# A change to a kernel

A Trainium2 kernel in raw Bass. Each change is traced through the code before it is run; then its result is given, and at the end why.

## The inputs

From the reference program:

~~~python
D_MODEL = 1024
BATCH = 1
SEQ = 512
DEPTH = 2
N_MIXERS = 2
CHUNK = 128
GMLP_WIDTH = D_MODEL
GMLP_GROUPS = 8
GMLP_GROUP_DIM = GMLP_WIDTH // GMLP_GROUPS
RWKV_HEAD = 64
RWKV_HEADS = D_MODEL // RWKV_HEAD
DECAY_LORA = 64
AAA_LORA = 64
MV_LORA = 32
GATE_LORA = 160
D_FF = 4 * D_MODEL
N_A = (DEPTH + 1) // 2
N_B = DEPTH // 2
N_VRES = max(N_B - 1, 0)
ALPHA = (2.0 * DEPTH) ** 0.25
BETA = (8.0 * DEPTH) ** -0.25
LN_EPS = 1e-5
GN_EPS = 64e-5
kernel_name = 'hybrid_gmlp_rwkv7_deepnorm_trunk'
~~~

The reference program's inputs, by name, type and shape:

~~~text
x: float32 [1, 512, 1024]
ln1_g: float32 [2, 1024]
ln1_b: float32 [2, 1024]
ln2_g: float32 [2, 1024]
ln2_b: float32 [2, 1024]
ffn_w1: float32 [2, 1024, 4096]
ffn_w2: float32 [2, 4096, 1024]
gm_w_in: float32 [1, 1024, 2048]
gm_vn_g: float32 [1, 1024]
gm_vn_b: float32 [1, 1024]
gm_ws: float32 [1, 8, 128, 128]
gm_bs: float32 [1, 8, 128]
gm_w_out: float32 [1, 1024, 1024]
rw_mu: float32 [1, 6, 1024]
rw_w_rkv: float32 [1, 3, 1024, 1024]
rw_w0: float32 [1, 1024]
rw_w1: float32 [1, 1024, 64]
rw_w2: float32 [1, 64, 1024]
rw_a0: float32 [1, 1024]
rw_a1: float32 [1, 1024, 64]
rw_a2: float32 [1, 64, 1024]
rw_g1: float32 [1, 1024, 160]
rw_g2: float32 [1, 160, 1024]
rw_k_k: float32 [1, 1024]
rw_k_a: float32 [1, 1024]
rw_r_k: float32 [1, 16, 64]
rw_gn_g: float32 [1, 1024]
rw_gn_b: float32 [1, 1024]
rw_w_o: float32 [1, 1024, 1024]
rw_v0: float32 [0, 1024]
rw_v1: float32 [0, 1024, 32]
rw_v2: float32 [0, 32, 1024]
~~~

## The kernel

This version passes the check below. Parts that the changes do not touch are left out, as marked.

~~~python
import math
from contextlib import ExitStack
import concourse.bass as bass
from concourse import mybir
P = 128
SLOTS = 4
LN_EPS = 1e-5
GN_EPS = 64e-5
BASE = 8
LEVELS = (8, 16)
Q = 32
ALU = mybir.AluOpType
ACT = mybir.ActivationFunctionType
AX = mybir.AxisListType
# ... lines 15 to 23 left out
class Step:
    def __init__(self, i):
        self.i, self.t, self.half = i, i // 2, i % 2
    def nth(self, per_step, k):
        return self.i * per_step + k
    def loaded(self):
        return 16 * (self.t + 1)
def trunk(nc, x, ln1_g, ln1_b, ln2_g, ln2_b, ffn_w1, ffn_w2, gm_w_in, gm_vn_g, gm_vn_b, gm_ws, gm_bs,
          gm_w_out, rw_mu, rw_w_rkv, rw_w0, rw_w1, rw_w2, rw_a0, rw_a1, rw_a2, rw_g1, rw_g2, rw_k_k,
          rw_k_a, rw_r_k, rw_gn_g, rw_gn_b, rw_w_o, out):
    _, S, D = x.shape
# ... lines 35 to 38 left out
    HALF = D // 2
    HEADS, N = rw_r_k.shape[1:]
    LORA, GLORA = rw_w1.shape[2], rw_g1.shape[2]
    HH = HEADS // 2
    PAIRS = HH // 2
    DECAY = -math.exp(-0.5)
    MID = P // 2
    assert (S, D, HALF) == (512, 1024, 512) and GROUPS == KT and HH * N == HALF
# ... lines 47 to 61 left out
    first_slab, first_act, at, act_at = {}, {}, 0, 0
# ... lines 63 to 68 left out
    with ExitStack() as ctx:
        here = [(nc.sbuf_base + 31) // 32 * 32]
        def sb(name, shape, dtype=F32, at=None):
            size = 4
            for s in shape[1:]:
                size *= s
            where = here[0] if at is None else at
            if at is None:
                here[0] += (size + 31) // 32 * 32
            place[name] = where
            return nc.alloc_sbuf_tensor_at(name, shape, dtype, offset=where)
# ... lines 80 to 82 left out
        raw = sb("raw", [P, SLOTS, D])
        w_hi = sb("w_hi", [P, SLOTS, D], F32R)
        w_lo = sb("w_lo", [P, SLOTS, D], F32R)
        a_hi = sb("a_hi", [P, SLOTS, S], F32R)
        a_lo = sb("a_lo", [P, SLOTS, S], F32R)
        PAD = 8
        xT = sb("xT", [P, KT, PAD + S])
        x_tok = sb("x_tok", [P, TT, D])
        xT_hi = sb("xT_hi", [P, KT, S], F32R)
        xT_lo = sb("xT_lo", [P, KT, S], F32R)
        big = sb("big", [P, FT, S])
        gains = sb("gains", [P, 2, D])
        ident = sb("ident", [P, P])
        relu = sb("relu", [P, 2, S])
        stats = sb("stats", [P, 2, 6])
        mean_var = sb("mean_var", [P, 2])
        std = sb("std", [P, 1])
        rstd = sb("rstd", [P, 1])
        v_tok = sb("v_tok", [P, TT, D], at=place["big"])
        uT = sb("uT", [P, KT, S], at=place["big"] + 16384)
        gatedT = sb("gatedT", [P, KT, S], at=place["big"] + 32768)
        ws_in = sb("ws_in", [P, GROUPS, P], at=place["big"] + 49152)
        wsT = sb("wsT", [P, GROUPS, P], at=place["big"] + 53248)
        bs_all = sb("bs_all", [P, GROUPS, P], at=place["big"] + 57344)
        cursor = [0, 0]
        def over(name, shape):
# ... lines 109 to 113 left out
            return sb(name, shape, at=where)
        cursor[:] = place["big"] + (FT * S - 4 * D) * 4, place["gains"]
        k_k, k_a, r_k = (over(name, [P, D]) for name in ("k_k", "k_a", "r_k"))
        start = over("start", [P, 2, PAIRS, P])
# ... lines 118 to 142 left out
        late = over("late", [P, 2, 2, HALF])
        SIG, AA, KK, RR = range(4)
        GG, VV = range(2)
        tok_ar = over("tok_ar", [P, 2, HALF])
        tok_bk = over("tok_bk", [P, 3, 2, HALF])
        A_, R_, B_, K_ = range(4)
        turned4 = over("turned4", [P, 2, PAIRS, 4, P])
# ... lines 150 to 152 left out
        xs, yc, y_square, rk, bonus_v = (over(name, [P, HALF]) for name in ("xs", "yc", "y_square", "rk", "bonus_v"))
        cursor[:] = place["raw"] + D * 4, place["x_tok"]
        gram = over("gram", [P, 2, HH, 4, P])
# ... lines 156 to 164 left out
        cursor[0] = cursor[1] - TT * D * 4
        assert place["us"] + HALF * 4 <= cursor[0]
        y_tok = over("y_tok", [P, TT, D])
        yT = sb("yT", [P, KT, S], at=place["early"])
        gn = sb("gn", [P, 2, D], at=place["gains"])
        mu = sb("mu", [P, 6, KT])
        mu_rows = sb("mu_rows", [6 * KT, P])
        halves = sb("halves", [P, 2])
# ... lines 173 to 179 stand in the diff
        raw_in = [sem(f"raw_in{j}") for j in range(SLOTS)]
        w_hi_ready, w_lo_ready, slab_used = sem("w_hi_ready"), sem("w_lo_ready"), sem("slab_used")
        a_hi_ready, a_lo_ready = sem("a_hi_ready"), sem("a_lo_ready")
        tile_summed = sem("tile_summed")
        bank_read = sem("bank_read")
        squared = sem("squared")
        v_read = sem("v_read")
        x_in = [sem(f"x_in{t}") for t in range(TT)]
# ... lines 188 to 200 left out
        late_used = sem("late_used")
# ... lines 202 to 204 left out
        tok_ready, rk_ready, turned_summed, turned_ready = sem("tok_ready"), sem("rk_ready"), sem("turned_summed"), sem("turned_ready")
        gram_summed, gram_ready, base_ready = sem("gram_summed"), sem("gram_ready"), sem("base_ready")
# ... lines 207 to 219 left out
        prep_linked, end_linked, pool_linked, rk_scaled = (
            sem("prep_linked"), sem("end_linked"), sem("pool_linked"), sem("rk_scaled"))
        y_turned, yT_ready = [sem("y_turned0"), sem("y_turned1")], [sem("yT_ready0"), sem("yT_ready1")]
        STEPS = 2 * TT
        CUM, HALVES, X_BANK, U_BANK, Y_BANK, LEVEL, ROWS = 4, 5, 2, 3, 7, 0, 1
        GRAM = (2, 3, 5, 6)
        TURN_BANK = (0, 1, 4, 5, 6, 0, 1, 7)
        def quadrant(m):
# ... lines 228 to 234 stand in the diff
            def load(name, source, i, j):
                n0 = first_slab[name]
                if n0 + j >= SLOTS or not isinstance(i, int) or i > 0:
                    sp.wait_ge(w_lo_ready, i * SLOTS + (n0 + j - SLOTS + 1))
                dst = raw[:, j, :]
                if KIND[name] == "columns":
                    dst = dst.rearrange("p (k c) -> p k c", c=P)
                sp.dma_start(dst, source(i * SLOTS + j)).then_inc(raw_in[j], 16)
# ... lines 243 to 246 left out
            def load_late(t, half):
                sp.dma_start(late[:, half, :, :],
                             proj[4:6, t, :, half * HALF:(half + 1) * HALF].rearrange("u p n -> p u n")
                             ).then_inc(late_in[half], 16)
            for name, _, count, source in stream:
                if count == KT:
                    for i in range(count // SLOTS):
                        for j in range(SLOTS):
# ... lines 255 to 257 left out
                            if (name, i, j) == ("rw_out", 0, 1):
# ... lines 259 to 266 left out
                                for step in range(2, STEPS + 1):
                                    if step < STEPS:
# ... lines 269 to 271 left out
                                    if step > 2:
                                        sp.wait_ge(late_used, step - 2)
                                        load_late((step - 1) // 2, (step - 1) % 2)
                                sp.wait_ge(y_summed, STEPS - 1)
                            load(name, source, i, j)
                        if (name, i) == ("v", 0):
# ... lines 278 to 281 left out
                            for half, vector in enumerate((gm_vn_g, gm_vn_b)):
                                sp.dma_start(gains[:, half, :], vector.partition_broadcast(P).rearrange("p a n -> p (a n)")
                                             ).then_inc(gains_in, 16)
                        if (name, i) == ("key", 0):
# ... lines 286 to 291 left out
                            for g, vector in enumerate((rw_gn_g, rw_gn_b)):
# ... lines 293 to 319 left out
        def _(pool):
# ... lines 321 to 341 left out
            def then(instruction):
                pool.wait_ge(pool_done, done.inc(instruction))
            def keep(out, compare, pattern, base, by_partition):
                then(nc.gpsimd.affine_select(out=out, in_=out, compare_op=compare, fill=0.0, base=base,
                                             pattern=pattern, channel_multiplier=by_partition))
            then(nc.gpsimd.memset(keep_before[:], 1.0))
            keep(keep_before[:, 0, :], ALU.is_gt, [[1, P]], 0, -1)
            keep(keep_before[:, 1, :], ALU.is_ge, [[1, P]], 0, -1)
            then(nc.gpsimd.memset(keep_block[:], 1.0))
# ... lines 351 to 353 left out
            then(nc.gpsimd.memset(keep_near[:], 1.0))
# ... lines 355 to 358 left out
            for b, level in zip(LEVELS, keep_level):
                then(nc.gpsimd.memset(level[:], 0.0))
                for m in range(P // Q):
                    odd = level[quadrant(m), :].rearrange("p (m e c) -> p m e c", e=2, c=b)[:, :, 1, :]
                    then(nc.gpsimd.memset(odd, 1.0))
                    keep(odd, ALU.is_ge, [[-2 * b, Q // (2 * b)], [0, b]], 0, 1)
                    keep(odd, ALU.is_ge, [[2 * b, Q // (2 * b)], [0, b]], b - 1, -1)
            then(nc.gpsimd.memset(cumulate[0:MID, :], -DECAY))
            then(nc.gpsimd.memset(cumulate[MID:P, :], DECAY))
            keep(cumulate[0:MID, :], ALU.is_gt, [[-1, P]], 0, 1)
            keep(cumulate[MID:P, :], ALU.is_ge, [[1, P]], -MID, -1)
            then(nc.gpsimd.memset(halves[:], 0.0))
            then(nc.gpsimd.memset(halves[0:MID, 0:1], DECAY))
# ... lines 372 to 376 left out
            def level_of(q, level):
# ... lines 378 to 380 left out
                nc.gpsimd.tensor_tensor(level_m[level][:], diag[:],
                                        keep_level[level][:].unsqueeze(1).broadcast_to([P, HH, Q]), ALU.mult
# ... lines 383 to 391 left out
            def scale_k(n):
# ... lines 393 to 397 left out
                link(1, nc.gpsimd.tensor_tensor(k_gain[:], now[:, AA, :], gain, ALU.mult))
                link(2, nc.gpsimd.tensor_tensor(k_gain[:], k_gain[:], gain, ALU.subtract))
                pool.wait_ge(kk_scaled, n.nth(1, 1))
                link(3, nc.gpsimd.tensor_tensor(k_gain[:], k_gain[:], now[:, KK, :], ALU.mult))
                nc.gpsimd.tensor_tensor(now[:, KK, :], now[:, KK, :], k_gain[:], ALU.add).then_inc(k_ready, 1)
            def bonus_terms(n):
                half, col = n.half, slice(n.half * HALF, (n.half + 1) * HALF)
# ... lines 405 to 408 left out
                nc.gpsimd.tensor_tensor(rk[:], early[:, half, RR, :], early[:, half, KK, :], ALU.mult
                                        ).then_inc(rk_scaled, 1)
                pool.wait_ge(rk_scaled, n.nth(1, 1))
                nc.gpsimd.tensor_tensor(rk[:], rk[:], r_k[:, col], ALU.mult).then_inc(rk_ready, 1)
            def finish(s):
                half, col = s.half, slice(s.half * HALF, (s.half + 1) * HALF)
                def link(k, instruction):
                    instruction.then_inc(pool_linked, 1)
                    pool.wait_ge(pool_linked, s.nth(5, k))
                def heads(ap):
                    return ap.rearrange("p (h n) -> p h n", n=N)
                def per_head(k):
                    return small[:, k, :].unsqueeze(2).broadcast_to([P, HH, N])
# ... lines 422 to 428 stand in the diff
                link(4, nc.gpsimd.tensor_tensor(yc[:], yc[:], gn[:, 1, col], ALU.add))
# ... lines 430 to 450 stand in the diff
        def _(act):
            def load_gains(q, g, b):
                act.wait_ge(x_ready if q > 1 else v_ready, max(q - 1, 1) * TT)
                nc.scalar.dma_start(gains[:, 0, :], g.partition_broadcast(P).rearrange("p a n -> p (a n)")
                                    ).then_inc(gains_in, 16)
                nc.scalar.dma_start(gains[:, 1, :], b.partition_broadcast(P).rearrange("p a n -> p (a n)")
                                    ).then_inc(gains_in, 16)
# ... lines 458 to 584 left out
            def projected(u, t, function, weights=None):
# ... lines 586 to 592 left out
                nc.scalar.dma_start(proj[(SIG, AA, 4 + GG, KK, RR, 4 + VV)[u], t], stage[:, z % 2, :]).then_inc(stage_out[z % 2], 16)
# ... lines 594 to 596 left out
            def norm_of(n):
                act.wait_ge(ss_ready, n.nth(1, 1))
                nc.scalar.activation(small[:, NORM, :], small[:, SQ, :], ACT.Sqrt).then_inc(norm_ready, 1)
# ... lines 600 to 603 left out
            for u, function in enumerate((ACT.Sigmoid, ACT.Sigmoid, ACT.Copy)):
# ... lines 605 to 609 left out
            for u, name in enumerate(products):
# ... lines 611 to 618 left out
                if name == "value":
                    square_kk(Step(0))
                    norm_of(Step(0))
# ... lines 622 to 627 left out
                            left_operand(u + 1, 0)
                        act.wait_ge(slab_used, n0 + KT)
                    projected(3 + u, t, ACT.Copy)
            def decays_of(n):
                act.wait_ge(lx_ready, n.nth(1, 1))
                nc.scalar.activation(decays[:, n.i % 3], bank[HALVES][:, 0:2 * PAIRS].rearrange("p (a b) -> p a b", b=2),
                                     ACT.Exp).then_inc(exp_ready, 1)
                nc.scalar.activation(p_prev[:], p_prev[:], ACT.Exp).then_inc(exp_ready, 1)
# ... lines 636 to 642 stand in the diff
                for m in range(P // Q):
                    nc.scalar.activation(diag[quadrant(m), :, :], gram[quadrant(m), q.half, :, B_A, quadrant(m)], ACT.Copy
                                         ).then_inc(diag_ready, 1)
            TOP, BOTTOM = slice(0, MID), slice(MID, P)
            def copy_xa(s):
                act.wait_ge(x_summed, s.nth(1, 1))
                nc.scalar.activation(xs[TOP, :], bank[X_BANK][TOP, :], ACT.Copy).then_inc(chain_copied, 1)
            def copy_ua(s):
# ... lines 651 to 670 left out
            def square_y(s):
                act.wait_ge(yc_ready, s.nth(1, 1))
                nc.scalar.activation(y_square[:], yc[:], ACT.Square).then_inc(yq_ready, 1)
            def std_y(s):
                act.wait_ge(yvar_ready, s.nth(1, 1))
                nc.scalar.activation(small[:, YSTD, :], small[:, YVAR, :], ACT.Sqrt).then_inc(ystd_ready, 1)
            def turned_pairs(n):
                for p in range(PAIRS):
# ... lines 679 to 698 stand in the diff
                copy_left(q, 1)
                if n:
                    turned_pairs(n)
                copy_left(q, 2)
# ... lines 703 to 716 stand in the diff
                                     bank[TURN_BANK[2 * t + h]][:].rearrange("p (k t) -> p k t", t=P), ACT.Copy
                                     ).then_inc(yT_ready[h], 1)
            copy_xa(last_step)
            ahead(KT // SLOTS - 1, AHEAD, first_slab["value"])
            turned_y(0, 0)
            turned_y(0, 1)
            copy_ua(last_step)
            turned_y(1, 0)
            turned_y(1, 1)
            copy_xb(last_step)
            turned_y(2, 0)
            turned_y(2, 1)
            copy_ub(last_step)
            turned_y(3, 0)
            act.wait_ge(yT_ready[0], TT)
            act.wait_ge(y_summed, STEPS)
# ... lines 733 to 735 left out
            square_y(last_step)
            ahead(KT // SLOTS - 1, AHEAD + 1, first_slab["value"])
            left_y(1)
            std_y(last_step)
# ... lines 740 to 747 left out
            act.wait_ge(late_used, STEPS)
# ... lines 749 to 760 left out
        def _(dve):
            done = Tally(dve_done)
            def then(instruction):
                dve.wait_ge(dve_done, done.inc(instruction))
            then(nc.vector.memset(xT[:, :, 0:PAD], 0.0))
            then(nc.vector.memset(relu[:], 0.0))
# ... lines 767 to 781 left out
            def normalise(y, var_before, result, between=None):
# ... lines 783 to 785 left out
                then(nc.vector.bn_aggr(mean_var[:], stats[:].rearrange("p h s -> p (h s)")))
                nc.vector.tensor_scalar(mean_var[:, 1:2], mean_var[:, 1:2], LN_EPS, None, ALU.add
# ... lines 788 to 791 left out
                then(nc.vector.reciprocal(rstd[:], std[:]))
                then(nc.vector.scalar_tensor_tensor(y, y, mean_var[:, 0:1], gains[:, 0, :],
                                                    ALU.subtract, ALU.mult))
                nc.vector.scalar_tensor_tensor(y, y, rstd[:, 0:1], gains[:, 1, :],
                                               ALU.mult, ALU.add).then_inc(result, 1)
            def residual_norm(name, which, times, split=True):
                dve.wait_ge(gains_in, 32 * (which + 2))
                product = row_products.index(name)
                for t in range(TT):
# ... lines 801 to 804 left out
                    for h in range(2):
                        y = x_tok[:, t, h * HALF:(h + 1) * HALF]
                        last = done.inc(nc.vector.scalar_tensor_tensor(y, y, ALPHA, bank[2 * t + h][:],
                                                                       ALU.mult, ALU.add))
# ... lines 809 to 813 left out
                    normalise(x_tok[:, t, :], (which + 1) * TT + t, x_ready, low_first if early_low else None)
# ... lines 815 to 817 left out
            def low_x(t, times):
                for h in range(2):
                    k = slice(4 * h, 4 * h + 4)
# ... lines 821 to 825 left out
            def split_x(t, times):
                dve.wait_ge(xT_ready, times * 2 * TT + 2 * (t + 1))
                here = slice(t * P, (t + 1) * P)
                src = xT[:, :, PAD + t * P:PAD + (t + 1) * P]
                then(nc.vector.tensor_copy(xT_hi[:, :, here], src))
                for h in range(2):
                    k = slice(4 * h, 4 * h + 4)
# ... lines 833 to 844 left out
            for g in range(GROUPS):
# ... lines 846 to 848 left out
                nc.vector.tensor_tensor(chunk, bank[4 + g % 4][:].rearrange("p (c t) -> p c t", t=P),
                                        bs_all[:, g:g + 1, :].broadcast_to([P, TT, P]), ALU.add
                                        ).then_inc(gated, 1)
                dve.wait_ge(gated, 2 * g + 1)
                nc.vector.tensor_tensor(gatedT[:, g, :], gatedT[:, g, :], uT[:, g, :], ALU.mult
# ... lines 854 to 859 left out
            def mlp(layer, up_before):
                def square(i, j):
                    dve.wait_ge(bank_read, i * SLOTS + (up_before + j + 1))
                    nc.vector.tensor_tensor(big[:, i * SLOTS + j, :], relu[:, j % 2, :], relu[:, j % 2, :],
                                            ALU.mult).then_inc(squared, 1)
# ... lines 865 to 883 left out
            def mix_into(dst, k, m):
                return nc.vector.scalar_tensor_tensor(dst, xxT[:, k, :], mu[:, m, k:k + 1], xT[:, k, PAD:],
                                                      ALU.mult, ALU.add)
            for k in range(KT):
                dve.wait_ge(xT_ready, 3 * 2 * TT - (1 if k < KT // 2 else 0))
                then(nc.vector.tensor_tensor(xxT[:, k, :], xT[:, k, PAD - 1:PAD - 1 + S], xT[:, k, PAD:],
# ... lines 890 to 892 left out
                for m, which in enumerate((W_MIX, A_MIX, G_MIX)):
                    mix_into(lora_mix[:, k % 2, m, :], k, which).then_inc(lora_mixed, 1)
            then(nc.vector.memset(low_w[LORA:LORA + 1, :], 1.0))
            nc.vector.memset(low_a[LORA:LORA + 1, :], 1.0).then_inc(ones_ready, 1)
            for u, (name, which) in enumerate((("key", K_MIX), ("receptance", R_MIX), ("value", V_MIX))):
                m0 = first_act[name]
                def mix_slab(k):
                    if u * KT + k >= SLOTS:
                        dve.wait_ge(a_lo_ready, m0 + k - SLOTS + 1)
                    mix_into(mix[:, k % SLOTS, :], k, which).then_inc(x_mixed, 1)
# ... lines 903 to 910 left out
            def by_head(ap):
                return ap.rearrange("p (h n) -> p h n", n=N)
            def per_head(k):
                return small[:, k, :].unsqueeze(2).broadcast_to([P, HH, N])
# ... lines 915 to 920 left out
            def scale_kk(n):
                dve.wait_ge(early_in[n.half], n.loaded())
                nc.vector.tensor_tensor(kkn[:], early[:, n.half, KK, :], k_k[:, n.half * HALF:(n.half + 1) * HALF],
                                        ALU.mult).then_inc(kk_scaled, 1)
            def sum_kk(n):
                dve.wait_ge(kk_squared, n.nth(1, 1))
                nc.vector.tensor_reduce(small[:, SQ, :], by_head(scratch[:]), AX.X, ALU.add).then_inc(ss_ready, 1)
            def decay_before(n):
                dve.wait_ge(cum_summed, n.nth(1, 1))
                nc.vector.scalar_tensor_tensor(p_prev[:], early[:, n.half, SIG, :], -DECAY, bank[CUM][:],
                                               ALU.mult, ALU.add).then_inc(lx_ready, 1)
            def normalise_kk(n):
                dve.wait_ge(norm_ready, n.nth(1, 1))
                prep_link(n, 1, nc.vector.tensor_scalar(small[:, NORM, :], small[:, NORM, :], 1e-12, None, ALU.max))
                prep_link(n, 2, nc.vector.reciprocal(small[:, RNORM, :], small[:, NORM, :]))
                prep_link(n, 3, nc.vector.tensor_tensor(by_head(kkn[:]), by_head(kkn[:]), per_head(RNORM), ALU.mult))
            def scale_b(n):
                prep_link(n, 4, nc.vector.scalar_tensor_tensor(scratch[:], kkn[:], -1.0, early[:, n.half, AA, :],
                                                               ALU.mult, ALU.mult))
            def decay_ab(n):
                if n.i:
                    dve.wait_ge(turned_summed, n.nth(PAIRS, 0))
                dve.wait_ge(exp_ready, n.nth(4, 2))
                nc.vector.tensor_tensor(tok_ar[:, A_, :], kkn[:], p_prev[:], ALU.mult).then_inc(tok_ready, 1)
# ... lines 945 to 947 left out
                nc.vector.tensor_tensor(tok_bk[:, n.i % 3, 0, :], scratch[:], p_inv[:], ALU.mult).then_inc(tok_ready, 1)
            def decay_kr(n):
                now = early[:, n.half]
                dve.wait_ge(k_ready, n.nth(1, 1))
                dve.wait_ge(exp_ready, n.nth(4, 3))
                nc.vector.tensor_tensor(tok_bk[:, n.i % 3, 1, :], now[:, KK, :], p_inv[:], ALU.mult).then_inc(tok_ready, 1)
                dve.wait_ge(exp_ready, n.nth(4, 4))
# ... lines 955 to 963 stand in the diff
                    return
                dve.wait_ge(exp_ready, 4 * (s.i + 2) + 1)
                nc.vector.tensor_tensor(passing[:], decays[:, s.i % 3, :, 1], decays[:, (s.i + 2) % 3, :, 0],
                                        ALU.mult).then_inc(state_moved, 1)
                dve.wait_ge(s_summed, s.nth(1, 1))
                for e in range(2):
                    rows_, cols_ = slice(e * N, (e + 1) * N), slice(e * N, (e + 1) * N)
                    now = start[rows_, s.half, :, cols_]
                    nc.vector.tensor_tensor(now, bank[ROWS][rows_, 0:PAIRS * N].rearrange("p (a v) -> p a v", v=N), now,
                                            ALU.add).then_inc(state_moved, 1)
                dve.wait_ge(state_moved, s.nth(3, 3))
                for e in range(2):
                    rows_, cols_ = slice(e * N, (e + 1) * N), slice(e * N, (e + 1) * N)
                    now = start[rows_, s.half, :, cols_]
                    nc.vector.tensor_tensor(now, now, passing[rows_, :].unsqueeze(2).broadcast_to([N, PAIRS, N]),
                                            ALU.mult).then_inc(start_ready, 1)
            def centre_y(s):
                dve.wait_ge(y_summed, s.nth(1, 1))
                end_link(s, 1, nc.vector.tensor_reduce(small[:, YSUM, :], by_head(bank[Y_BANK][:]), AX.X, ALU.add))
                end_link(s, 2, nc.vector.tensor_scalar(small[:, YSUM, :], small[:, YSUM, :], 1.0 / N, None, ALU.mult))
                if s.i:
                    dve.wait_ge(late_used, s.i)
                nc.vector.tensor_tensor(by_head(yc[:]), by_head(bank[Y_BANK][:]), per_head(YSUM), ALU.subtract
                                        ).then_inc(yc_ready, 1)
            def variance_y(s):
                dve.wait_ge(yq_ready, s.nth(1, 1))
                end_link(s, 3, nc.vector.tensor_reduce(small[:, YVAR, :], by_head(y_square[:]), AX.X, ALU.add))
                nc.vector.tensor_scalar(small[:, YVAR, :], small[:, YVAR, :], 1.0 / N, GN_EPS, ALU.mult, ALU.add
                                        ).then_inc(yvar_ready, 1)
            def rstd_y(s):
                dve.wait_ge(ystd_ready, s.nth(1, 1))
                nc.vector.reciprocal(small[:, YR, :], small[:, YSTD, :]).then_inc(yr_ready, 1)
            def all_heads(mask):
                return mask[:].unsqueeze(1).broadcast_to([P, HH, Q])
            LINKS = 1 + 2 * (BASE - 1) + 2
            def link(q, k, instruction):
# ... lines 1000 to 1009 stand in the diff
                dve.wait_ge(diag_ready, q.nth(4, 4))
                link(q, 1, nc.vector.tensor_tensor(in_block[:], diag[:], all_heads(keep_near), ALU.mult))
                link(q, 2, nc.vector.tensor_reduce(
                    block_n[:], in_block[:].rearrange("p h (m c) -> p h c m", c=BASE), AX.X, ALU.add))
                nc.vector.tensor_tensor(spread[:].rearrange("p j h c -> p j (h c)"),
                                        block_n[:].rearrange("p h c -> p (h c)").unsqueeze(1).broadcast_to([P, BASE, HH * BASE]),
                                        select[:].unsqueeze(2).broadcast_to([P, BASE, HH * BASE]), ALU.mult
                                        ).then_inc(spread_ready, 1)
            def invert_blocks(q):
                dve.wait_ge(replicated, q.nth(1, 1))
                block_rows = bank[ROWS][:].rearrange("p (j h c) -> p h j c", j=BASE, h=HH)
                for c in range(1, BASE):
                    link(q, 2 * c + 1, nc.vector.tensor_tensor(terms[:, :, c, 0:c], block_inv[:, :, 0:c],
                                                               block_rows[:, :, 0:c, c], ALU.mult))
                    link(q, 2 * c + 2, nc.vector.tensor_reduce(block_inv[:, :, c:c + 1], terms[:, :, c, 0:c + 1],
                                                               AX.X, ALU.add))
# ... lines 1026 to 1028 left out
                link(q, LINKS, nc.vector.tensor_tensor(
                    grown[:].rearrange("p h (m c) -> p h m c", c=BASE),
                    block_inv[:].unsqueeze(2).broadcast_to([P, HH, Q // BASE, BASE]),
                    keep_near[:].rearrange("p (m c) -> p m c", c=BASE).unsqueeze(1).broadcast_to([P, HH, Q // BASE, BASE]),
                    ALU.mult))
                nc.vector.transpose(grown_t[:].rearrange("p h c -> p (h c)"), grown[:].rearrange("p h c -> p (h c)")
                                    ).then_inc(base_ready, 1)
            def grow(q, level):
                dve.wait_ge(level_summed, q.nth(6, 2 * level + 2))
# ... lines 1038 to 1048 stand in the diff
                    normalise_kk(n)
                    scale_b(n)
                    decay_ab(n)
# ... lines 1052 to 1069 stand in the diff
            normalise_kk(first_step)
            scale_b(first_step)
            decay_before(first_step)
            decay_ab(first_step)
            decay_kr(first_step)
            dve.wait_ge(slab_used, first_slab["rw_out"])
            then(nc.vector.memset(inverse[:], 0.0))
            nc.vector.memset(start[:], 0.0).then_inc(zeroed, 1)
            then(nc.vector.tensor_reduce(select[:], ident[:].rearrange("p (m j) -> p j m", j=BASE), AX.X, ALU.add))
            for c in range(BASE):
                here = select[:, c:c + 1].broadcast_to([P, HH])
                then(nc.vector.tensor_copy(terms[:, :, c, c], here))
                if c == 0:
                    then(nc.vector.tensor_copy(block_inv[:, :, 0], here))
            for z in range(2):
                dve.wait_ge(stage_out[z], 16 * 6 * TT // 2)
            sum_bonus(first_step)
            mask_grams(first_step)
# ... lines 1088 to 1098 stand in the diff
            low_y(1)
            rstd_y(last_step)
            dve.wait_ge(yr_ready, STEPS)
            then(nc.vector.tensor_tensor(by_head(yc[:]), by_head(yc[:]), per_head(YR), ALU.mult))
            then(nc.vector.tensor_tensor(yc[:], yc[:], gn[:, 0, col], ALU.mult))
            then(nc.vector.tensor_tensor(yc[:], yc[:], gn[:, 1, col], ALU.add))
            then(nc.vector.tensor_tensor(yc[:], yc[:], bonus_v[:], ALU.add))
            nc.vector.tensor_tensor(y_tok[:, TT - 1, col], yc[:], late[:, half, GG, :], ALU.mult).then_inc(late_used, 1)
# ... lines 1107 to 1112 left out
        def _(pe):
# ... lines 1114 to 1116 left out
            def row_tile(j, t, start, stop):
                tok = slice(t * P, (t + 1) * P)
# ... lines 1119 to 1160 left out
            def column_slab(i, j, n0, tokens=slice(0, S), used=True):
                pe.wait_ge(w_hi_ready, i * SLOTS + (n0 + j + 1))
                pe.wait_ge(w_lo_ready, i * SLOTS + (n0 + j + 1))
                for k in range(KT):
                    col = slice(k * P, (k + 1) * P)
# ... lines 1166 to 1221 left out
            def mlp(layer, norms, splits, up_before, turning):
                n0 = first_slab[f"up{layer}"]
                pe.wait_ge(xT_split, splits + TT)
                for f in range(SLOTS):
                    column_slab(0, f, n0, slice(0, 2 * P), False)
# ... lines 1227 to 1229 left out
                for f in range(SLOTS):
                    column_slab(0, f, n0, slice(2 * P, S))
# ... lines 1232 to 1242 left out
            for k in range(KT):
                for m, products in enumerate((((4, lw1[:, k, :]),), ((5, la1[:, k, :]),),
# ... lines 1245 to 1255 left out
            for u, terms in enumerate((((low_w, lw2),), ((low_a, la2),), ((low_g, lg2), (low_gb, lg2b)))):
                for t in range(TT):
                    if (u, t) == (0, 2):
                        pe.wait_ge(low_ready, 4)
                    for h in range(2):
                        if u:
                            pe.wait_ge(proj_read, 8 * (u - 1) + 2 * t + h + 1)
                        for n, (a, w) in enumerate(terms):
# ... lines 1264 to 1267 left out
            for u, name in enumerate(("key", "receptance", "value")):
                row_product(name, KT, None, lambda t: pe.wait_ge(proj_read, 8 * (u + 2) + 2 * t + 2))
            pe.wait_ge(masks_ready, 1)
            def head(ap, h):
                return ap[:, h * N:(h + 1) * N]
            def log_decays(n):
                sig = early[:, n.half, SIG, :]
                pe.wait_ge(early_in[n.half], n.loaded())
                if n.i:
                    pe.wait_ge(gram_ready, n.nth(HH, 0))
                nc.tensor.matmul(bank[CUM][:], cumulate[:], sig, start=True, stop=True)
                for p in range(PAIRS):
                    last = nc.tensor.matmul(bank[HALVES][:, 2 * p:2 * p + 2], sig[:, p * P:(p + 1) * P],
                                            halves[:], start=True, stop=True)
                last.then_inc(cum_summed, 1)
            def turn_tokens(n):
                pe.wait_ge(exp_ready, n.nth(4, 4))
                pe.wait_ge(tok_ready, n.nth(4, 4))
                for p in range(PAIRS):
                    c = slice(p * P, (p + 1) * P)
                    for a, source in enumerate((tok_ar[:, A_, c], tok_ar[:, R_, c],
# ... lines 1289 to 1304 stand in the diff
            def replicate(q):
                pe.wait_ge(spread_ready, q.nth(1, 1))
                if q.i >= 2:
                    pe.wait_ge(start_ready, 2 * (q.i - 1))
                nc.tensor.matmul(bank[ROWS][:], keep_block[:], spread[:].rearrange("p j h c -> p (j h c)"),
                                 start=True, stop=True).then_inc(replicated, 1)
            def small_blocks(out, a, b):
                for h in range(HH):
                    for m in range(P // Q):
                        last = nc.tensor.matmul(out[quadrant(m), h * Q:(h + 1) * Q], a[quadrant(m), h, :],
                                                b[quadrant(m), h, :], start=True, stop=True)
# ... lines 1316 to 1327 left out
            def corner_left(q):
                pe.wait_ge(level_grown, q.nth(2, 2))
                for h in range(HH):
                    for m in (0, 2):
                        last = nc.tensor.matmul(bank[LEVEL][quadrant(m + 1), h * Q:(h + 1) * Q],
                                                gram[quadrant(m), q.half, h, B_A, quadrant(m + 1)],
# ... lines 1334 to 1343 left out
            TOP, BOTTOM = slice(0, MID), slice(MID, P)
            def x_product(s):
# ... lines 1346 to 1348 left out
                if s.i + 1 < STEPS:
                    pe.wait_ge(gram_ready, HH * (s.i + 1) + 6)
                for p in range(PAIRS):
                    nc.tensor.matmul(bank[X_BANK][:, p * P:(p + 1) * P], turned4[:, s.half, p, A_, :], start[:, s.half, p, :],
                                     start=p == 0, stop=False, skip_group_check=True)
                    for h in (2 * p, 2 * p + 1):
                        last = nc.tensor.matmul(head(bank[X_BANK], h), gram[:, s.half, h, K_A, :],
                                                head(late[:, s.half, VV, :], h), start=False, stop=True,
# ... lines 1357 to 1366 left out
            def x_carry(s):
                pe.wait_ge(chain_copied, s.nth(4, 2))
                for h in range(HH):
                    last = nc.tensor.matmul(head(bank[X_BANK], h)[BOTTOM, :], gram[TOP, s.half, h, B_A, BOTTOM],
# ... lines 1371 to 1378 left out
            def state_change(s):
                if s.i + 2 >= STEPS:
                    return
                pe.wait_ge(chain_copied, s.nth(4, 4))
                for h in range(HH):
                    p, e = h // 2, h % 2
                    dst = bank[ROWS][e * N:(e + 1) * N, p * N:(p + 1) * N]
                    nc.tensor.matmul(dst, head(tok_bk[:, s.i % 3, 0, :], h), head(us, h), start=p == 0, stop=False,
                                     skip_group_check=True)
                    last = nc.tensor.matmul(dst, head(tok_bk[:, s.i % 3, 1, :], h), head(late[:, s.half, VV, :], h),
                                            start=False, stop=True, skip_group_check=True)
                last.then_inc(s_summed, 1)
            def y_known(s):
                if s.i:
                    pe.wait_ge(yc_ready, s.i)
                for p in range(PAIRS):
                    nc.tensor.matmul(bank[Y_BANK][:, p * P:(p + 1) * P], turned4[:, s.half, p, R_, :], start[:, s.half, p, :],
                                     start=p == 0, stop=False, skip_group_check=True)
                    for h in (2 * p, 2 * p + 1):
                        nc.tensor.matmul(head(bank[Y_BANK], h), gram[:, s.half, h, K_R, :],
                                         head(late[:, s.half, VV, :], h), start=False, stop=False,
                                         skip_group_check=True)
            def y_rest(s):
                pe.wait_ge(chain_copied, s.nth(4, 4))
                for h in range(HH):
# ... lines 1404 to 1410 stand in the diff
                    log_decays(n)
                replicate(q)
                if s:
                    u_top(s)
                    y_known(s)
                    x_carry(s)
                level_left(q, 0)
                if s:
                    u_bottom(s)
                level_right(q, 0)
                if s:
                    state_change(s)
                level_left(q, 1)
                if s:
                    y_rest(s)
                level_right(q, 1)
                if n:
# ... lines 1428 to 1443 stand in the diff
                pe.wait_ge(late_used, 2 * t + h + 1)
                for k in range(4):
                    last = nc.tensor.transpose(bank[TURN_BANK[2 * t + h]][:, k * P:(k + 1) * P],
                                               y_tok[:, t, (4 * h + k) * P:(4 * h + k + 1) * P], ident[:])
                last.then_inc(y_turned[h], 1)
            x_product(last_step)
            pe.wait_ge(placed, 4 * STEPS)
            pe.wait_ge(corner_ready, 2 * STEPS)
            turn_y(0, 0)
            turn_y(0, 1)
            u_top(last_step)
            turn_y(1, 0)
            turn_y(1, 1)
            y_known(last_step)
            x_carry(last_step)
# ... lines 1459 to 1462 left out
            u_bottom(last_step)
            y_rest(last_step)
# ... lines 1465 to 1497 left out
~~~

## The check

Each version is built for the chip and then run in the instruction-level simulator with its race detector on. The run must end, and the outputs must be finite and agree with the reference within bounds. A version can fail by a data race, a semaphore race, a deadlock, NaN or inf, wrong values, a read of memory that it has not written, or a refusal by the build. The simulator fills memory that was never written with NaN and refuses most reads of bytes that still belong to an earlier tile.

## Change 1, to the kernel above

~~~diff
--- before.py
+++ after.py
@@ -173,7 +173,7 @@
         select = sb("select", [P, BASE])
         decays = sb("decays", [P, 3, PAIRS, 2])
         passing = sb("passing", [P, PAIRS])
-        small = sb("small", [P, 10, HH])
+        small = sb("small", [P, 11, HH])
         SQ, NORM, RNORM, YSUM, YVAR, YSTD, YR, BONUS = range(8)
         proj = nc.dram_tensor("proj", (6, TT, P, D), F32, kind="Internal").ap()
         bank = [ctx.enter_context(nc.psum_tensor(f"bank{b}", [P, S], F32)) for b in range(8)]
@@ -228,7 +228,8 @@
             return slice(Q * m, Q * (m + 1))
         def steps(iteration):
             for i in range(STEPS):
-                iteration(Step(i), Step(i - 1) if i else None, Step(i + 1) if i + 1 < STEPS else None)
+                iteration(Step(i), Step(i - 1) if i else None, Step(i + 1) if i + 1 < STEPS else None,
+                          Step(i - 2) if i > 1 else None)
         block = ctx.enter_context(nc.Block())
         @block.sync
         def _(sp):
@@ -422,7 +423,7 @@
                 pool.wait_ge(late_in[half], s.loaded())
                 pool.wait_ge(bonus_ready, s.nth(1, 1))
                 link(1, nc.gpsimd.tensor_tensor(heads(bonus_v[:]), heads(late[:, half, VV, :]),
-                                                per_head(BONUS + s.i % 3), ALU.mult))
+                                                per_head(BONUS + s.i % 4), ALU.mult))
                 pool.wait_ge(yr_ready, s.nth(1, 1))
                 link(2, nc.gpsimd.tensor_tensor(heads(yc[:]), heads(yc[:]), per_head(YR), ALU.mult))
                 link(3, nc.gpsimd.tensor_tensor(yc[:], yc[:], gn[:, 0, col], ALU.mult))
@@ -430,21 +431,22 @@
                 link(5, nc.gpsimd.tensor_tensor(yc[:], yc[:], bonus_v[:], ALU.add))
                 nc.gpsimd.tensor_tensor(y_tok[:, s.t, col], yc[:], late[:, half, GG, :], ALU.mult
                                         ).then_inc(late_used, 1)
-            def iteration(q, s, n):
+            def iteration(q, s, n, before):
                 for level in range(len(LEVELS)):
                     level_of(q, level)
                 if n:
                     scale_k(n)
                     bonus_terms(n)
+                if before:
+                    finish(before)
                 place_diagonal(q)
-                if s:
-                    finish(s)
             pool.wait_ge(a_lo_ready, first_act["value"] + KT)
             scale_k(Step(0))
             for z in range(2):
                 pool.wait_ge(stage_out[z], 16 * 6 * TT // 2)
             bonus_terms(Step(0))
             steps(iteration)
+            finish(Step(STEPS - 2))
             pool.wait_ge(y_summed, STEPS)
             low_groups(first_slab["rw_out"] // SLOTS, SLABS // SLOTS)
         @block.scalar
@@ -636,7 +638,7 @@
                 nc.scalar.activation(p_inv[:], bank[CUM][:], ACT.Exp, scale=-1.0).then_inc(exp_ready, 1)
                 nc.scalar.activation(p_mid[:], bank[CUM][:], ACT.Exp).then_inc(exp_ready, 1)
             def copy_diagonal(q):
-                act.wait_ge(gram_ready, q.nth(HH, HH))
+                act.wait_ge(gram_ready, q.nth(HH, PAIRS))
                 if q.i:
                     act.wait_ge(level_ready, q.nth(2, 0))
                     act.wait_ge(spread_ready, q.nth(1, 0))
@@ -679,20 +681,21 @@
                     act.wait_ge(turned_summed, n.nth(PAIRS, p + 1))
                     nc.scalar.activation(turned4[:, n.half, p].rearrange("p a t -> p (a t)"), bank[GRAM[p]][:],
                                          ACT.Copy).then_inc(turned_ready, 1)
-            def iteration(q, s, n):
+            def iteration(q, s, n, before):
                 copy_diagonal(q)
                 if s:
                     copy_xa(s)
+                if before:
+                    std_y(before)
                 if n:
                     square_kk(n)
                 if s:
                     copy_ua(s)
                 if n:
                     decays_of(n)
+                    norm_of(n)
                 if s:
                     copy_xb(s)
-                if n:
-                    norm_of(n)
                 copy_left(q, 0)
                 if s:
                     copy_ub(s)
@@ -703,14 +706,13 @@
                 if s:
                     square_y(s)
                 copy_corner(q)
-                if s:
-                    std_y(s)
             decays_of(Step(0))
             for z in range(2):
                 act.wait_ge(stage_out[z], 16 * 6 * TT // 2)
             turned_pairs(Step(0))
             steps(iteration)
             last_step = Step(STEPS - 1)
+            std_y(Step(STEPS - 2))
             def turned_y(t, h):
                 act.wait_ge(y_turned[h], t + 1)
                 nc.scalar.activation(yT[:, 4 * h:4 * h + 4, t * P:(t + 1) * P],
@@ -955,9 +957,9 @@
                 nc.vector.tensor_tensor(tok_ar[:, R_, :], now[:, RR, :], p_mid[:], ALU.mult).then_inc(tok_ready, 1)
             def sum_bonus(n):
                 dve.wait_ge(rk_ready, n.nth(1, 1))
-                if n.i >= 3:
-                    dve.wait_ge(late_used, n.i - 2)
-                nc.vector.tensor_reduce(small[:, BONUS + n.i % 3, :], by_head(rk[:]), AX.X, ALU.add
+                if n.i >= 4:
+                    dve.wait_ge(late_used, n.i - 3)
+                nc.vector.tensor_reduce(small[:, BONUS + n.i % 4, :], by_head(rk[:]), AX.X, ALU.add
                                         ).then_inc(bonus_ready, 1)
             def pass_state(s):
                 if s.i + 2 >= STEPS:
@@ -1000,10 +1002,11 @@
                 instruction.then_inc(base_linked, 1)
                 dve.wait_ge(base_linked, q.nth(LINKS + len(LEVELS), k))
             def mask_grams(n):
-                for h in range(HH):
-                    dve.wait_ge(gram_summed, n.nth(HH, h + 1))
-                    nc.vector.tensor_tensor(gram[:, n.half, h, :, :].rearrange("p (g a) t -> p g a t", a=2),
-                                            bank[GRAM[h % 4]][:].rearrange("p (g a t) -> p g a t", g=2, a=2),
+                for k in range(2 * PAIRS):
+                    p, g = k % PAIRS, k // PAIRS
+                    dve.wait_ge(gram_summed, n.nth(HH, k + 1))
+                    nc.vector.tensor_tensor(gram[:, n.half, 2 * p:2 * p + 2, 2 * g:2 * g + 2, :],
+                                            bank[GRAM[p]][:].rearrange("p (e a t) -> p e a t", e=2, a=2),
                                             keep_before[:].unsqueeze(1).broadcast_to([P, 2, 2, P]),
                                             ALU.mult).then_inc(gram_ready, 1)
             def spread_rows(q):
@@ -1038,11 +1041,16 @@
                 flat = grown[:].rearrange("p h c -> p (h c)")
                 link(q, LINKS + level + 1, nc.vector.tensor_tensor(flat, bank[LEVEL][:, HH * Q:], flat, ALU.add))
                 nc.vector.transpose(grown_t[:].rearrange("p h c -> p (h c)"), flat).then_inc(level_grown, 1)
-            def iteration(q, s, n):
+            def iteration(q, s, n, before):
                 spread_rows(q)
+                if before:
+                    variance_y(before)
                 if n:
                     scale_kk(n)
                     sum_kk(n)
+                if before:
+                    rstd_y(before)
+                if n:
                     decay_before(n)
                 invert_blocks(q)
                 if n:
@@ -1052,18 +1060,13 @@
                 grow(q, 0)
                 if n:
                     decay_kr(n)
-                if s:
-                    pass_state(s)
-                if n:
                     sum_bonus(n)
                 grow(q, 1)
                 if s:
                     centre_y(s)
+                    pass_state(s)
                 if n:
                     mask_grams(n)
-                if s:
-                    variance_y(s)
-                    rstd_y(s)
             first_step, last_step = Step(0), Step(STEPS - 1)
             scale_kk(first_step)
             sum_kk(first_step)
@@ -1088,11 +1091,13 @@
             steps(iteration)
             def low_y(k):
                 low_of(k // SLOTS, k % SLOTS, first_act["rw_out"], lambda k: yT[:, k, :])
+            variance_y(Step(STEPS - 2))
+            rstd_y(Step(STEPS - 2))
             dve.wait_ge(late_used, STEPS - 1)
             centre_y(last_step)
             half, col = last_step.half, slice(last_step.half * HALF, (last_step.half + 1) * HALF)
             dve.wait_ge(gn_in, 32)
-            then(nc.vector.tensor_tensor(by_head(bonus_v[:]), by_head(late[:, half, VV, :]), per_head(BONUS + last_step.i % 3),
+            then(nc.vector.tensor_tensor(by_head(bonus_v[:]), by_head(late[:, half, VV, :]), per_head(BONUS + last_step.i % 4),
                                          ALU.mult))
             low_y(0)
             variance_y(last_step)
@@ -1289,16 +1294,16 @@
                                                 tok_bk[:, n.i % 3, 0, c], tok_bk[:, n.i % 3, 1, c])):
                         last = nc.tensor.transpose(bank[GRAM[p]][:, a * P:(a + 1) * P], source, ident[:])
                     last.then_inc(turned_summed, 1)
-            def interactions(n, heads):
-                for h in heads:
-                    p, e = h // 2, h % 2
-                    pe.wait_ge(turned_ready, n.nth(PAIRS, max(h % 4, p) + 1))
-                    if h >= 4:
-                        pe.wait_ge(gram_ready, n.nth(HH, h - 3))
-                    r = slice(e * N, (e + 1) * N)
-                    for g, which in enumerate((B_, K_)):
-                        last = nc.tensor.matmul(bank[GRAM[h % 4]][:, g * 2 * P:(g + 1) * 2 * P],
-                                                turned4[r, n.half, p, which, :],
+            def interactions(n, g):
+                for p in range(PAIRS):
+                    if g:
+                        pe.wait_ge(gram_ready, n.nth(HH, p + 1))
+                    else:
+                        pe.wait_ge(turned_ready, n.nth(PAIRS, p + 1))
+                    for e in range(2):
+                        r = slice(e * N, (e + 1) * N)
+                        last = nc.tensor.matmul(bank[GRAM[p]][:, e * 2 * P:(e + 1) * 2 * P],
+                                                turned4[r, n.half, p, (B_, K_)[g], :],
                                                 turned4[r, n.half, p, 0:2, :].rearrange("p a t -> p (a t)"),
                                                 start=True, stop=True)
                     last.then_inc(gram_summed, 1)
@@ -1404,7 +1409,7 @@
                     last = nc.tensor.matmul(head(bank[Y_BANK], h), gram[:, s.half, h, B_R, :], head(us, h), start=False,
                                             stop=True, skip_group_check=True)
                 last.then_inc(y_summed, 1)
-            def iteration(q, s, n):
+            def iteration(q, s, n, before):
                 if s:
                     x_product(s)
                 if n:
@@ -1428,16 +1433,17 @@
                     turn_tokens(n)
                 corner_left(q)
                 if n:
-                    interactions(n, range(0, 4))
+                    interactions(n, 0)
                 corner_right(q)
                 if n:
-                    interactions(n, range(4, HH))
+                    interactions(n, 1)
             pe.wait_ge(proj_read, 8 * 5 + 6)
             log_decays(Step(0))
             pe.wait_ge(proj_read, 8 * 6)
             pe.wait_ge(zeroed, 1)
             turn_tokens(Step(0))
-            interactions(Step(0), range(HH))
+            interactions(Step(0), 0)
+            interactions(Step(0), 1)
             steps(iteration)
             last_step = Step(STEPS - 1)
             def turn_y(t, h):
~~~

### Trace

1. Hunks in order.
- `small` grows to `[P, 11, HH]`; `steps` passes a fourth step, `before` = `Step(i - 2)`.
- Pool: bonus row `% 4`; `finish(before)` moves ahead of `place_diagonal(q)`; tail `finish(Step(STEPS - 2))`.
- ScalarE: `copy_diagonal` waits for `gram_ready` at `q.nth(HH, PAIRS)`; `std_y` moves to `before`; `norm_of` moves ahead of `copy_xb`; tail `std_y(Step(6))`.
- VectorE: `sum_bonus` uses four rows; `mask_grams` goes by pair `p` and group `g`; `variance_y` and `rstd_y` move to `before`; `pass_state` follows `centre_y`; tail additions.
- TensorE: `interactions(n, g)` fills `bank[GRAM[p]]` with two heads, `e` = 0, 1.

2. Constants. HEADS 16, N 64, HH 8, PAIRS 4, HALF 512, STEPS 8, GRAM (2, 3, 5, 6), X_BANK 2, U_BANK 3, HALVES 5, ROWS 1, Y_BANK 7. BONUS is 7, so the rows are 7 to 10 and 11 rows hold them. The growth is 32 bytes per partition.

3. Gram contents. `mask_grams` runs k = 0..7: k = 0 writes heads 0, 1, slots 0:2; k = 3 heads 6, 7, slots 0:2; k = 4 heads 0, 1, slots 2:4; k = 7 heads 6, 7, slots 2:4. The bank holds `(e a t)` = 2·2·128 = 512 columns, matching the destination `[P, 2, 2, P]`. The old layout put `g` on slot pairs with B first; the new `2 * g:2 * g + 2` gives B slots 0, 1 and K slots 2, 3. The values land where they did before. One input is PSUM and one is SBUF, which VectorE allows.

4. Counts. `gram_summed` gets 4 per call and two calls per step, so 8 = HH. `gram_ready` gets 8. For step 1, `copy_diagonal` waits for 8 + 4 = 12, after all g = 0 masks, and reads `B_A`, a B slot by the order `(B_, K_)` (its definition is left out). That read is covered.

5. Bank reuse inside `interactions`. For g = 0, `turned_ready >= 4n + p + 1` means `turned_pairs` has copied `bank[GRAM[p]]` out and written `turned4[.., p]`, the only pair read. For g = 1, `gram_ready >= 8n + p + 1` is the mask k = p that emptied the same bank. Both close.

6. The unchanged wait in `x_product`: `gram_ready >= HH * (s.i + 1) + 6`. In the old order bank 2 was read at h = 0, 4 and bank 3 at h = 1, 5, so 6 freed both. In the new order bank 2 is read at k = 0, 4 and bank 3 at k = 1, 5, so 6 still frees both. For s = 0 the value is 14. It also exceeds 8, so all K slots of step s are written. `log_decays(n)` waits for `8n`, which frees bank 5. The bodies of `corner_left` and the `u_` products wait on lines partly left out; they read step q or s after VectorE has passed `mask_grams` of that step.

7. Question: do the two matmuls that write one bank come from one row tile? The operands are `turned4[r, ...]` with `r = slice(e * N, (e + 1) * N)`. For e = 0 both operands sit on partitions 0:64, for e = 1 on 64:128. The Trainium skill, TensorE: Matmul & The Clock Gate, states that the row of the tile position comes from the operands' start partition, and that matmuls in distinct row groups run concurrently. So these are row tiles 0 and 64.
The outputs are `bank[GRAM[p]][:, 0:256]` and `bank[GRAM[p]][:, 256:512]`, both on all 128 partitions, so all four quadrants of one bank. The loop `for e in range(2)` holds no wait, and only `last` increments a semaphore.
In the old code `e` was fixed for a head, so the two matmuls into `bank[GRAM[h % 4]]` shared one row tile, and the neighbouring head, on the other tile, wrote another bank. The change swaps that pairing.
The Trainium skill, PSUM — Partial Sum Buffer, states that different row tiles cannot access one bank at the same time, that software must synchronise them, and that two such writes into one bank and quadrant raise the collision error, at disjoint columns as the tiling rule covers the bank. Program order of matmul starts does not separate them, since they overlap. The first case is `interactions(Step(0), 0)`, p = 0, bank 2, before the step loop. It recurs in all 64 pairs. This is an unordered bank conflict on every schedule.

8. `start=True` twice in one bank clears only the written-bits; each matmul is a whole group and the first's data stays, so no value is lost from that.

9. The `yc` chain, trip 2 (q = 2, s = 1, n = 3, before = 0). ScalarE `square_y(0)` ran at the end of trip 1, giving `yq_ready` 1. VectorE `variance_y(0)` gives `yvar_ready` 1; ScalarE `std_y(0)` stands after `copy_diagonal(2)` and `copy_xa(1)`; VectorE `rstd_y(0)` follows `sum_kk(3)`, which needs `square_kk(3)`, issued after `std_y(0)`, needing only `scale_kk(3)`. No cycle forms. `centre_y(1)` waits `late_used >= 1`, from Pool `finish(0)`, which follows `bonus_terms(3)`; that needs `scale_k(3)` and `level_of(2, ·)`, fed by `copy_diagonal(2)`. All are earlier than `centre_y(1)` and independent of it. The waits inside `level_of` are left out.

10. Overwrites in that chain. `square_y(1)` rewrites `y_square` after `yc_ready` 2, which follows `variance_y(0)` and `finish(0)` through `late_used`. `variance_y(1)` rewrites YVAR in trip 3, after `rstd_y(0)` waited for `ystd_ready` 1. `rstd_y(1)` rewrites YR after `centre_y(1)` waited for `finish(0)`. The `end_link` order stays centre(0) 1, 2, variance(0) 3, centre(1) 4, 5.

11. Bonus rows. `sum_bonus(4)` in trip 3 writes row 7, last read by `finish(0)`; it waits `late_used >= 1`. `sum_bonus(7)` writes row 10 after `late_used >= 4`, which is `finish(3)` in trip 5. Both are met.

12. `late`. `load_late` of step 2 waits `late_used >= 1`, now reached in trip 2; `x_product(2)` needs it in trip 3, so the load is later but reachable.

13. `pass_state(s)` after `centre_y(s)`. `replicate(q)` waits `start_ready >= 2 * (q.i - 1)`: for q = 3 that is 4, from `pass_state(1)` in trip 2, which stands behind `centre_y(1)` and itself waits on other engines only for `s_summed` and `exp_ready` from the same trip. TensorE reaches `interactions` without it, and bank 1 stays guarded.

14. Tail. `before` covers steps 0 to 5; the tails add step 6 on ScalarE, VectorE and Pool, giving `late_used` 7 for `dve.wait_ge(late_used, STEPS - 1)`. ScalarE `std_y(6)` needs `variance_y(6)`, which needs `square_y(6)` from trip 7. `copy_xa(7)` follows without a cycle, and `turn_y(3, 0)` waits for 7.

15. Weighing. Layout, counts, bonus rows and the delayed normalisation close on printed lines, and no deadlock appears. The fault in step 7 is met first, in the prologue, and on every schedule: two row tiles write bank 2 with nothing between them. The forecast is a reported PSUM bank conflict.

Verdict before the run: it fails with a data race (chance of passing: 17 in 100).

### Result

The version failed with a data race.

~~~text
PsumBankConflict: PSUM bank conflict (core 0): PE WRITE(bank2) and the earlier PE WRITE(bank2) both use PSUM bank 2, partitions 0-31, and nothing orders them: the earlier instruction is PE instruction #3007 and engine PE is only synchronized with PE instructions through #2994. PSUM collision: two Tensor Engine matmuls from different row tiles (stationary operands at SBUF partitions 0 and 64, tiling mode 64x128) write the same PSUM bank quadrant (partitions 0-127 and 0-127) without ordering. The PE array runs different row tiles of one tiling mode concurrently; on trn2 this is NRT error 1004 (PSUM_COLLISION) at 4 or more fp32 columns per matmul and silently wrong sums at 1-2 columns.
Prior Instruction I-6539 :  PE Matmult wait:S[turned_ready]>=1 out=[dt.float32@bank2_set:[[512, 128], [1, 256]]] in=[dt.float32@turned4_101_set:[[4096, 64], [1, 256]], dt.float32@turned4_101_set+256:[[4096, 64], [1, 128]]] start_tensor_calc=True stop_tensor_calc=True tile_size=(64, 128) tile_position=(0, 0) 
Current Instruction I-6540 :  PE Matmult out=[dt.float32@bank2_set+256:[[512, 128], [1, 256]]] in=[dt.float32@turned4_101_set+262144:[[4096, 64], [1, 256]], dt.float32@turned4_101_set+262400:[[4096, 64], [1, 128]]] start_tensor_calc=True stop_tensor_calc=True tile_size=(64, 128) tile_position=(64, 0)  update:S[gram_summed]++1
~~~

## Trying a fix

Step 7 found it: I-6539 and I-6540 are e = 0 and e = 1 of interactions(Step(0), 0), row tiles 0 and 64, both writing bank2, partitions 0-127. Each bank must hold two heads of one parity, with the mask's destination matched.

~~~diff
--- before.py
+++ after.py
@@ -1006,5 +1006,6 @@
                     p, g = k % PAIRS, k // PAIRS
                     dve.wait_ge(gram_summed, n.nth(HH, k + 1))
-                    nc.vector.tensor_tensor(gram[:, n.half, 2 * p:2 * p + 2, 2 * g:2 * g + 2, :],
+                    four = gram[:, n.half, 4 * (p // 2):4 * (p // 2) + 4, :, :].rearrange("p (m e) a t -> p m e a t", e=2)
+                    nc.vector.tensor_tensor(four[:, :, p % 2, 2 * g:2 * g + 2, :],
                                             bank[GRAM[p]][:].rearrange("p (e a t) -> p e a t", e=2, a=2),
                                             keep_before[:].unsqueeze(1).broadcast_to([P, 2, 2, P]),
@@ -1300,10 +1301,11 @@
                         pe.wait_ge(gram_ready, n.nth(HH, p + 1))
                     else:
-                        pe.wait_ge(turned_ready, n.nth(PAIRS, p + 1))
-                    for e in range(2):
-                        r = slice(e * N, (e + 1) * N)
-                        last = nc.tensor.matmul(bank[GRAM[p]][:, e * 2 * P:(e + 1) * 2 * P],
-                                                turned4[r, n.half, p, (B_, K_)[g], :],
-                                                turned4[r, n.half, p, 0:2, :].rearrange("p a t -> p (a t)"),
+                        pe.wait_ge(turned_ready, n.nth(PAIRS, 2 * (p // 2) + 2))
+                    r = slice(p % 2 * N, (p % 2 + 1) * N)
+                    for m in range(2):
+                        pair = 2 * (p // 2) + m
+                        last = nc.tensor.matmul(bank[GRAM[p]][:, m * 2 * P:(m + 1) * 2 * P],
+                                                turned4[r, n.half, pair, (B_, K_)[g], :],
+                                                turned4[r, n.half, pair, 0:2, :].rearrange("p a t -> p (a t)"),
                                                 start=True, stop=True)
                     last.then_inc(gram_summed, 1)
~~~

The four banks now hold heads 0 and 2, 1 and 3, 4 and 6, 5 and 7, so each bank's two matmuls share a row tile. The turned_ready counts 2 and 4 cover both pairs read and the bank's own copy. Each g still gives four masks over all heads, so the other counts stand. The strided destination is new. The remaining risk is a second fault in the delayed yc chain or behind left-out waits, hidden by the prologue's stop. Chance of passing: 77 in 100.

The patched version failed with a data race.

~~~text
RaceCondition: Serialization hazard (Pool instruction with Q7 core 2 reading SBUF partitions 32-47 then Pool instruction with Q7 core 0 reading SBUF partitions 32-47): the earlier instruction is Pool instruction #212 and engine Pool is only synchronized with Pool instructions through #211 when the current instruction issues; two Q7 cores both reading, or both writing, the same 16 SBUF partitions at the same time can corrupt data and hang the Pool engine (seen on trn2 hardware). Make the Pool engine wait for the earlier instruction's completion before it issues the current one.
Earlier instruction:
I-836 :  PL TensorTensor wait:S[pool_linked]>=5 out=[dt.float32@y_tok_127_set:[[4096, 128], [1, 512]]] in=[dt.float32@yc_110_set:[[512, 128], [1, 512]], dt.float32@late_98_set:[[2048, 128], [1, 512]]] op=AluOpType.mult  update:S[late_used]++1
Current instruction:
[cut]
~~~

### A second try, on top of the first

The first fault is gone, and another that it hid now shows. I-836 waits for pool_linked >= 5, so it is the last product of finish(Step(0)), run in trip 2. It has all 128 partitions, so Q7 core 2 reads 32-47. The current instruction is cut; its core 0 on 32-47 means an operand starting at partition 32, likely in place_diagonal(q), whose body is left out. That call now follows finish(before) directly. I-836 raises late_used, which VectorE awaits only in centre_y(s), after both grow calls, so what place_diagonal awaits likely does not include it. Before the change bonus_terms(n), with its rk_scaled wait, stood between them. A repair must make Pool wait for that product. A late_used wait at count before.i + 1 right after finish(before) does so and keeps the new order. The tail's finish is followed by what followed it before.

~~~diff
--- before.py
+++ after.py
@@ -440,4 +440,5 @@
                 if before:
                     finish(before)
+                    pool.wait_ge(late_used, before.nth(1, 1))
                 place_diagonal(q)
             pool.wait_ge(a_lo_ready, first_act["value"] + KT)
~~~

finish(before) raises late_used to before.i + 1, exactly the awaited count, so Pool waits only on its own finished product and no cycle can form. Later increments come after this wait. The calls of level_of after place_diagonal were reached in trips 1 and 2 without a report, which speaks for that border. What remains open is the earlier copy_diagonal and the delayed chain in later trips and the tail, where left-out waits may hide a third fault. Chance of passing: 76 in 100.

The patched version passed the check.

The last run confirms both repairs together, in the simulator only, as the patched version was not run on a chip. They cure the faults and keep the change; banks 2 and 5 now wait for a second turned pair, and Pool finishes `finish(before)` before `place_diagonal(q)`. The role of `place_diagonal`, a left-out body, stays a guess. "must hold": a wait between the matmuls would also order them. "awaits only in `centre_y(s)`": `sum_bonus` waits too, one count lower.

## Why change 1 failed

Two rules decide the case. The first is the row-tile rule of the PSUM page that step 7 names: different row tiles may not write one bank and quadrant at once, and software must order them. The earlier kernel was protected because `e = h % 2` was fixed for `bank[GRAM[h % 4]]`.

The second rule is in the Trainium skill, GPSIMD Engine Reference: consecutive Pool instructions are no barrier between the Q7 cores. By the second message, where two cores both read, or both write, the same 16 partitions, Pool has to wait for the earlier instruction's completion before it issues the later one. The cores are counted from the start partition of the operand. The earlier kernel called `finish(s)` after `place_diagonal(q)`. In trips 2 to 6 the `place_diagonal` that followed it came after `bonus_terms(n)`, whose `rk_scaled` wait on a later Pool instruction covered the product of `finish`. In trip 7 only `level_of` stood between, whose waits are left out.

A chip would be harmed by the bank conflict: that page gives error 1004 from 4 fp32 columns per matmul, and these write 256. For the Q7 pair the second message gives corrupt data or a hang of the Pool engine on trn2.

The trace in hindsight. Step 7 decided the first failure, with the right pair, bank 2 and the prologue call; its 64 pairs (8 × 2 × 4) hold, and the message confirms that disjoint columns do not help. The trace missed the second fault: step 1 lists the move of `finish(before)` ahead of `place_diagonal(q)`, and steps 9 and 10 follow its waits and overwrites, but none asks which Q7 core serves which partitions. Step 15 therefore closed the delayed normalisation too early.

Several steps rested on left-out lines: step 4 (`B_A` as a B slot), step 9 ("needing only `scale_kk(3)`", the waits in `level_of`), step 10 (`end_link`), step 14 (the call `turn_y(3, 0)`). Step 6 covers s = 0 to 6 only: `if s.i + 1 < STEPS` skips that wait for s = 7, and the wait of 62 at s = 6 falls short of 64.

The given version stopped in the prologue. The patched version ran through the steps and the tail that steps 9 to 14 describe, and passed.

To carry over. When a change regroups which matmuls share a PSUM bank, list the start partition of the operands for each matmul into that bank. Two different row tiles of one tiling mode writing the same bank and quadrant need separate banks or quadrants, or a wait or an explicit drain between them, even at disjoint columns. When it moves a Pool instruction, check which Q7 core serves each partition in its new neighbours, counting from each operand's start partition. Put a completion wait or an explicit drain where different cores both read, or both write, the same 16 partitions and no wait between the two instructions already covers the earlier one's completion.
